# A change to a kernel

A Trainium2 kernel in Tile. Each change is traced through the code before it is run; then its result is given, and at the end why.

## The inputs

From the reference program:

~~~python
D_MODEL = 1024
BATCH = 1
SEQ = 1024
DEPTH = 2
N_EVEN = (DEPTH + 1) // 2
N_ODD = DEPTH // 2
DN_ALPHA = (2.0 * DEPTH) ** 0.25
DN_BETA = (8.0 * DEPTH) ** -0.25
RNN_WIDTH = D_MODEL // 2
RNN_HEADS = 8
RNN_HEAD_DIM = RNN_WIDTH // RNN_HEADS
CONV_WIDTH = 4
RG_C = 8.0
MLA_HEADS = 8
MLA_NOPE = 64
MLA_ROPE = 32
MLA_V = 64
MLA_Q_RANK = D_MODEL // 4
MLA_KV_RANK = D_MODEL // 8
MLA_WIDTH = MLA_HEADS * MLA_V
ROPE_THETA = 10000.0
Q_BLOCK = 128
AB_WIDTH = RNN_WIDTH + MLA_WIDTH
AB_IN = RNN_WIDTH + AB_WIDTH + MLA_Q_RANK + MLA_KV_RANK + MLA_ROPE
SSD_INNER = 2 * D_MODEL
SSD_HEAD_DIM = 64
SSD_HEADS = SSD_INNER // SSD_HEAD_DIM
SSD_GROUPS = 4
SSD_STATE = 128
SSD_CHUNK = 128
SSD_CONV_DIM = SSD_INNER + 2 * SSD_GROUPS * SSD_STATE
SSD_IN = SSD_INNER + SSD_CONV_DIM + SSD_HEADS
DEPTH_2 = 1
HEAD_DIM = 64
W_CONV = D_MODEL // 2
W_ATTN = D_MODEL - W_CONV
N_CONV_GROUPS = W_CONV // HEAD_DIM
N_ATTN_HEADS = W_ATTN // HEAD_DIM
CONV_K = 3
D_FF = 4 * D_MODEL
def setup_inputs(seed=0):
    out = dict(first_inputs(seed))
    for name, value in second_inputs(seed + 1).items():
        if name != "x":
            out[name + "_2"] = value
    return out
def setup_inputs(seed=0):
    import zlib
    import numpy as np
    out = dict(_drawn_inputs(seed))
    spreads = {}
    factors = {'ab_gate_a_b': 8.0,
     'ab_gate_x_b': 8.0,
     'mla_q_norm': 8.0,
     'mla_kv_norm': 8.0,
     'ssd_conv_b': 3.063,
     'g_ple_2': 39.678,
     'ab_conv_b': 2.729}
    for name, (base, spread) in spreads.items():
        noise = np.random.default_rng([zlib.crc32(name.encode()), seed]).standard_normal(out[name].shape)
        drawn = base * np.exp(spread * noise) if base else spread * noise
        out[name] = __import__('jax').numpy.asarray(drawn.astype(out[name].dtype))
    for name, factor in factors.items():
        out[name] = (out[name] * factor).astype(out[name].dtype)
    return out
~~~

## The kernel

This version passes the check below. Parts that the changes do not touch are left out, as marked.

~~~python
import math
from contextlib import ExitStack, contextmanager
import concourse.bass as bass
import concourse.tile as tile
from concourse import mybir
from concourse._compat import with_exitstack
F32 = mybir.dt.float32
F32R = mybir.dt.float32r
I32 = mybir.dt.int32
AF = mybir.ActivationFunctionType
A = mybir.AluOpType
AX = mybir.AxisListType
PSUM = bass.MemoryType.PSUM
T = 1024
D = 1024
HN = 512
NEG = -1.0e30
MARKS = []
OPT = dict(c1=0, DA=3, DC=3, NA=29, PA=8, HA=34,  NB=23, HB=7, SA='g', SC='g', FB=4, NP=11, NH=34, TA=3, TC=3)
ALPHA = 2.0 ** 0.5
MLA_SCALE = 96.0 ** -0.5
SB_SCALE = 64.0 ** -0.5
INV_FREQ = [
# ... lines 24 to 28 left out
VEC = {}
_VN = [("conv_w", 16), ("conv_b", 4), ("ga_b", 4), ("gx_b", 4), ("lam", 4), ("qn", 2), ("kvn", 1),
# ... lines 31 to 37 left out
NVEC = _o
class K:
    def __init__(self, ctx, tc, d, taps, stop):
# ... lines 41 to 44 left out
        self.cp = ctx.enter_context(tc.tile_pool(name="cp", bufs=1))
        self.wp = ctx.enter_context(tc.tile_pool(name="wp", bufs=3))
        self.dp = ctx.enter_context(tc.tile_pool(name="dp", bufs=1, space=bass.MemoryType.DRAM))
        cp = self.cp
        self.vec = cp.tile([128, NVEC], F32, name="vec")
        self.XH = [cp.tile([128, T], F32R, name=f"XH{k}") for k in range(8)]
        self.XL = [cp.tile([128, T], F32R, name=f"XL{k}") for k in range(8)]
        self.uid = 0
    @contextmanager
    def phase(self, ns, nh, nt=2, npv=0, tmp_p=False):
        self.ns, self.nh, self.nt, self.npv, self.tmp_p = ns, nh, nt, npv, tmp_p
        with ExitStack() as c:
            pool = lambda nm, **kw: c.enter_context(self.tc.tile_pool(name=self.nm(nm), bufs=1, reuse_waits="tile", **kw))
            self.ph = pool("ph")
            self.ap = pool("ap")
            self.pp = pool("pp", space=PSUM)
            yield
    def v(self, name, i=0, n=1):
        o, _ = VEC[name]
        return self.vec[:, o + i:o + i + n]
    def mark(self, s):
        MARKS.append((s, self.uid))
    def nm(self, s):
        self.uid += 1
        return f"{s}_{self.uid}"
    def tap(self, name, ap):
        if name in self.taps:
            self.nc.sync.dma_start(self.taps[name], ap)
    def P(self, nm, w=T):
        return self.ap.tile([128, w], F32, tag="P", bufs=self.ns, name=self.nm(nm))
    def R(self, nm):
        return self.ap.tile([128, T], F32R, tag="P", bufs=self.ns, name=self.nm(nm))
    def g(self):
        return self.pp.tile([128, T], F32, tag="g", bufs=2, name=self.nm("g"))
    def t1(self):
        return self.pp.tile([128, HN], F32, tag="t", bufs=self.nt, name=self.nm("t"))
    def u1(self):
        return self.pp.tile([128, HN], F32, tag="u", bufs=4 - self.nt - self.npv, name=self.nm("u"))
    @staticmethod
    def hs(t):
        return [t[:, 0:HN], t[:, HN:T]]
    def prs(self, hi, lo):
        return self.hs(hi), self.hs(lo)
    def pair(self, nm, sb):
        w0 = (2 * sb + 1) * 128
        if sb < 2:
            t = self.P(nm)
            return t[:, 0:w0], t[:, w0:2 * w0 + 128]
        return self.P(nm)[:, 0:w0], self.P(nm)[:, 0:w0 + 128]
    def spsum(self, how, W):
        if W <= HN and how != "g":
            return self.t1() if how == "t" else self.u1()
        return self.g()
    def X(self):
        return [self.prs(hi, lo) for hi, lo in zip(self.XH, self.XL)]
    def weights(self, ap, kt):
        nc = self.nc
        out = []
        for c in range(0, kt, 4):
            n = min(4, kt - c) * 128
            raw = self.wp.tile([128, HN], F32, tag="wr", bufs=3, name=self.nm("wr"))
            hi = self.wp.tile([128, HN], F32R, tag="wh", bufs=3, name=self.nm("wh"))
            lo = self.wp.tile([128, HN], F32R, tag="wl", bufs=3, name=self.nm("wl"))
            nc.sync.dma_start(raw[:, :n], ap[:, c * 128:c * 128 + n])
            nc.scalar.copy(hi[:, :n], raw[:, :n])
            nc.gpsimd.tensor_tensor(lo[:, :n], raw[:, :n], hi[:, :n].bitcast(F32), op=A.subtract)
            for j in range(n // 128):
                out.append((hi[:, j * 128:j * 128 + 128], lo[:, j * 128:j * 128 + 128]))
        return out
    def mm3(self, ps, w, a, start, stop):
        nc = self.nc
        nc.tensor.matmul(ps, w[0], a[0], start=start, stop=False)
        nc.tensor.matmul(ps, w[0], a[1], start=False, stop=False)
        nc.tensor.matmul(ps, w[1], a[0], start=False, stop=stop)
    def gemm(self, ps, w, act, n):
        kt = len(w)
        for k in range(kt):
            self.mm3(ps, w[k], (act[k][0][n], act[k][1][n]), k == 0, k == kt - 1)
    def gemm_full(self, ap, act, kt=None):
        w = self.weights(ap, kt or len(act))
        ps = self.g()
        self.gemm2(ps, w, act)
        return ps
    def halves(self, ws, act):
        out = [self.P("hv") for w in ws]
        for n in range(2):
            for o, w in zip(out, ws):
                ps = self.t1()
                self.gemm(ps, self.weights(w, len(act)), act, n)
                self.nc.scalar.copy(o[:, n * HN:n * HN + HN], ps)
        return out
    def gemm2(self, ps, w, act):
        kt = len(w)
        for k in range(kt):
            for n in range(2):
                s = slice(n * HN, n * HN + HN)
                self.mm3(ps[:, s], w[k], (act[k][0][n], act[k][1][n]), k == 0, k == kt - 1)
    def lo(self, eng, out, src, hi):
        eng.tensor_tensor(out, src, hi.bitcast(F32), op=A.subtract)
    def consts(self):
        nc, cp, d = self.nc, self.cp, self.d
        self.ident = cp.tile([128, 128], F32, name="ident")
        nc.sync.dma_start(self.ident, d["ident"])
        self.ident_r = cp.tile([128, 128], F32R, name="ident_r")
        nc.vector.tensor_copy(self.ident_r, self.ident)
        self.ones = cp.tile([128, 128], F32, name="ones")
        nc.vector.memset(self.ones, 1.0)
    def rstd_from(self, out, ps, scale, eps, times=1.0):
        nc, n = self.nc, out.shape[0]
        nc.scalar.preload_act_table_set("natural_log_exp_and_others")
        nc.scalar.activation(out, ps, AF.Ln, scale=scale, bias=self.eps_ap(eps)[:n])
        nc.scalar.activation(out, out, AF.Exp, scale=-0.5, bias=self.eps_ap(math.log(times))[:n] if times != 1.0 else 0.0)
    def eps_ap(self, eps):
        if not hasattr(self, "_eps"):
            self._eps = {}
        if eps not in self._eps:
            t = self.cp.tile([128, 1], F32, name=self.nm("eps"))
            self.nc.vector.memset(t, eps)
            self._eps[eps] = t
        return self._eps[eps]
    def rope_tables(self):
        nc = self.nc
        R = slice(64, 128)
        pi = self.ap.tile([128, T], I32, tag="P", bufs=self.ns, name="pos_i")
        nc.sync.dma_start(pi[R, :], self.d["pos"].partition_broadcast(64))
        fc = self.ph.tile([128, 2], F32, name="fc")
        nc.sync.dma_start(fc, self.d["fcol"])
        ang = self.P("ang")
        nc.vector.tensor_copy(ang[R], pi[R])
        nc.vector.tensor_scalar(ang[R], ang[R], fc[R, 0:1], None, op0=A.mult)
        kk = self.P("kk")
        nc.vector.tensor_scalar(kk[R], ang[R], 0.15915494309189535, 12582912.0, op0=A.mult, op1=A.add)
        nc.vector.tensor_scalar(kk[R], kk[R], -12582912.0, None, op0=A.add)
        c1 = 6.28125
        r1 = 2 * math.pi - c1
        c2 = math.floor(r1 * 2 ** 17) / 2 ** 17
        c3 = r1 - c2
        for c in (c1, c2, c3):
            nc.vector.scalar_tensor_tensor(ang[R], kk[R], -c, ang[R], op0=A.mult, op1=A.add)
        nc.vector.tensor_scalar(ang[R], ang[R], math.pi - 1e-6, -math.pi + 1e-6, op0=A.min, op1=A.max)
        cs = self.cs = self.P("cs")
        nc.vector.scalar_tensor_tensor(ang[64:96], ang[64:96], -1.0, ang[64:96], op0=A.mult, op1=A.max)
        hp = self.ph.tile([128, 1], F32, name="hp")
        nc.vector.memset(hp, math.pi / 2)
        nc.scalar.activation(cs[64:96], ang[64:96], AF.Sin, scale=-1.0, bias=hp[64:96])
        nc.scalar.activation(cs[96:128], ang[96:128], AF.Sin, scale=fc[96:128, 1:2])
    def start(self, wi):
        nc, P, R = self.nc, self.P, self.R
        ps = [self.hs(self.g()), self.hs(self.g()), [self.t1(), self.t1()], [self.u1(), self.u1()]]
        w = [(P("wr"), R("wh"), R("wl")) for m in range(4)]
        def wload(m, c):
            s = slice(c * HN, c * HN + HN)
            raw, hi, lo = (x[:, s] for x in w[m])
            nc.sync.dma_start(raw, wi[m][:, s])
            nc.scalar.copy(hi, raw)
            self.lo(nc.gpsimd, lo, raw, hi)
        def xload(k):
            raw = P("xr")
            nc.sync.dma_start(raw, self.d["xT"][k * 128:k * 128 + 128, :])
            nc.scalar.copy(self.XH[k], raw)
            self.lo(nc.vector, self.XL[k], raw, self.XH[k])
        wload(0, 0)
        xload(0)
        for m in range(1, 4):
            wload(m, 0)
        for k in range(1, 4):
            xload(k)
        for m in range(4):
            wload(m, 1)
        for k in range(4, 8):
            xload(k)
        X = self.X()
        for k in range(8):
            c = slice(k * 128, k * 128 + 128)
            for m in range(4):
                for n in range(2):
                    self.mm3(ps[m][n], (w[m][1][:, c], w[m][2][:, c]), (X[k][0][n], X[k][1][n]), k == 0, k == 7)
        return ps
    def phase_a(self):
        nc, v, P, R, d = self.nc, self.v, self.P, self.R, self.d
        wi = d["wa_in"]
        ps = self.start(wi)
        X = self.X()
# ... lines 228 to 232 left out
        RQ, RKV = P("RQ"), P("RKV")
        def evac(src, outs, gname):
            acc = None
            for i, p in enumerate(src):
                hi, lo = outs[i]
                sq = P("sq")
                for n in range(2):
# ... lines 240 to 242 left out
                    nc.scalar.activation(sq[:, s], p[n], AF.Square)
                if acc is not None:
                    nc.vector.tensor_tensor(sq, sq, acc, op=A.add)
                acc = sq
            return acc
        def norm(acc, rst, inv_n, times=1.0):
            for n in range(2):
                s = slice(n * HN, n * HN + HN)
                ps = self.t1()
                nc.tensor.matmul(ps, self.ones, acc[:, s], start=True, stop=True)
                self.rstd_from(rst[:, s], ps, inv_n, 1e-6, times)
# ... lines 254 to 263 left out
        self.krd = [self.dp.tile([32, T], F32, name=f"kr{y}d") for y in "hl"]
# ... lines 265 to 278 left out
        self.qd = [self.dp.tile([1024, T], F32, name=f"q{y}d") for y in "hl"]
        self.kd = [self.dp.tile([512, T], F32, name=f"k{y}d") for y in "hl"]
        def spill(ps, f, dst, k):
            x, hi, lo = P("x"), R("hi"), R("lo")
            nc.vector.tensor_tensor(x, ps, f, op=A.mult)
            nc.scalar.copy(hi, x)
            self.lo(nc.vector if k % 2 else nc.gpsimd, lo, x, hi)
            for a, b in zip(dst, (hi, lo)):
                nc.sync.dma_start(a[k * 128:k * 128 + 128, :], b.bitcast(F32))
# ... lines 288 to 298 left out
        self.ya = self.dp.tile([512, T], F32, name="ya")
        self.gd = self.dp.tile([512, T], F32, name="gd")
        for i in [4, 5, 6, 7, 0, 1, 2, 3]:
# ... lines 302 to 307 left out
            if i < 4:
                y = ys[i]
                nc.vector.scalar_tensor_tensor(y, y, 0.5, tg, op0=A.mult, op1=A.mult)
                nc.sync.dma_start(self.ya[i * 128:i * 128 + 128, :], y)
            else:
                nc.sync.dma_start(self.gd[i * 128 - 512:i * 128 - 384, :], tg)
        self.transposed_v(vf, self.XH)
    def rglru(self, X):
        nc, v, P, R, cp = self.nc, self.v, self.P, self.R, self.cp
        wi = self.d["wa_in"]
        hb = self.ph.tile([128, 8], F32, name="half_b")
        nc.vector.tensor_scalar(hb[:, 0:4], v("ga_b", 0, 4), 0.5, None, op0=A.mult)
        nc.vector.tensor_scalar(hb[:, 4:8], v("gx_b", 0, 4), 0.5, None, op0=A.mult)
        sp = self.ph.tile([128, 16], F32, name="sp")
# ... lines 322 to 325 left out
        nc.vector.tensor_tensor(sp[:, 0:4], sp[:, 0:4], sp[:, 8:12], op=A.add)
        nc.vector.tensor_scalar(sp[:, 4:8], sp[:, 0:4], 2.0, None, op0=A.mult)
        nc.vector.tensor_scalar(sp[:, 8:12], sp[:, 0:4], -4.0, None, op0=A.mult)
        wg = P("wg")
        wgh, wgl = R("wgh"), R("wgl")
        nc.sync.dma_start(wg, self.d["w_gate"])
        nc.scalar.copy(wgh, wg)
        self.lo(nc.gpsimd, wgl, wg, wgh)
        ys, st = [], {}
        def conv(i):
# ... lines 336 to 372 left out
    def transposed_v(self, vf, dst):
        nc = self.nc
        for kt in range(8):
            ps = self.t1()
            for p in range(4):
                nc.tensor.transpose(ps[:, p * 128:p * 128 + 128], vf[p][:, kt * 128:kt * 128 + 128], self.ident)
            o = dst[kt].rearrange("p (h c d) -> p h c d", h=8, c=2)
            s = ps.rearrange("p (h d) -> p h d", h=8)
            nc.scalar.copy(o[:, :, 0, :], s)
            self.lo(nc.vector, o[:, :, 1, :], s, o[:, :, 0, :])
    def av(self, h, sb, Pn, V, PT, out):
        nc = self.nc
        if sb % 2 == 0:
            self.pv = self.u1() if not self.npv else self.pp.tile([128, HN], F32, tag="pv", bufs=self.npv, name=self.nm("pv"))
        pv = self.pv[:, sb % 2 * 256:sb % 2 * 256 + 256]
        nk = 2 * sb + 2
        for k0 in range(0, nk, 2):
# ... lines 390 to 394 left out
            for j in range(2):
                for qi in range(2):
# ... lines 397 to 399 left out
                    nc.tensor.transpose(ps[:, c:c + 128], Pn[qi][:, (k0 + j) * 128:(k0 + j) * 128 + 128], self.ident)
            for x in [slice(0, 256), slice(384, 512)] if last else [slice(0, 512)]:
                y = slice(o + x.start, o + x.stop)
                nc.scalar.copy(th[:, y], ps[:, x])
                self.lo(nc.vector, tl[:, y], ps[:, x], th[:, y])
            for j in range(2):
                kt = k0 + j
                w = V[kt][:, h * 128:h * 128 + 128]
                c0 = 128 if kt == nk - 1 else 0
                s = slice(o + j * 256 + c0, o + j * 256 + 256)
                nc.tensor.matmul(pv[:, c0:256], w, th[:, s], start=kt == 0, stop=False)
                nc.tensor.matmul(pv[:, c0:256], w, tl[:, s], start=False, stop=kt == nk - 1)
        if sb % 2:
            tmp = self.ph.tile([64, HN], F32, tag="av", bufs=2, name=self.nm("avt"))
            nc.scalar.copy(tmp, self.pv[64:128])
            nc.vector.tensor_tensor(out, self.pv[0:64], tmp, op=A.add)
    def attend_a(self):
        nc, P, d = self.nc, self.P, self.d
        V = self.XH
        PT = [(self.XL[0], self.XL[1]), (self.XL[2], self.XL[3])]
        self.pt_i = 0
        m = P("m_raw")
        nc.sync.dma_start(m[:, :128], d["mask_le"])
        mask_le = self.ph.tile([128, 128], F32R, name="mask_le")
        nc.vector.tensor_copy(mask_le, m[:, :128])
        QH, QL = self.XL[4:6], self.XL[6:8]
        KH, KL = [[self.ph.tile([128, T], F32R, name=f"K{y}{i}") for i in range(2)] for y in "HL"]
# ... lines 427 to 432 left out
        def load(half, h):
            b = h % 2
            q, k = slice(half * HN, half * HN + HN), slice(0, half * HN + HN)
            for x in range(2):
                nc.sync.dma_start((QH, QL)[x][b][:, q].bitcast(F32), self.qd[x][h * 128:h * 128 + 128, q])
                nc.sync.dma_start((KH, KL)[x][b][0:64, k].bitcast(F32), self.kd[x][h * 64:h * 64 + 64, k])
        def scores(h, sb):
# ... lines 440 to 442 left out
            for i, p_ in zip((2 * sb, 2 * sb + 1), out):
                W = 128 * (i + 1)
                ps = self.spsum(OPT['SA'], W)
                q = (qh[:, i * 128:i * 128 + 128], ql[:, i * 128:i * 128 + 128])
                for c in range(0, W, HN):
                    e = min(W, c + HN)
                    last = e == W
                    self.mm3(ps[:, c:e], q, (kh[:, c:e], kl[:, c:e]), True, not last)
                    if last:
                        nc.tensor.matmul(ps[:, W - 128:W], self.ident_r, mask_le, start=False, stop=True)
                s_ = self.ph.tile([128, 2], F32, tag="st", bufs=8, name=self.nm("st"))
                m, r = s_[:, 0:1], s_[:, 1:2]
                nc.vector.reduce_max(m, ps[:, :W], axis=AX.X, negate=True)
                nc.scalar.activation(p_, ps[:, :W], AF.Exp, bias=m, accum_out=r)
                nc.vector.reciprocal(r, r)
                nc.gpsimd.tensor_tensor(p_, p_, r.to_broadcast([128, W]), op=A.mult)
            st[h, sb] = out
        def finish(h, sb):
            pr, j = divmod(h, 2)
            half = sb // 2
            if (half, pr) not in y:
                y[half, pr] = self.h("y")
            self.av(h, sb, st.pop((h, sb)), V, PT, y[half, pr][64 * j:64 * j + 64])
        act = [None] * 8
        def rnn_act(n):
            for i in range(4):
                x = self.h("ya")
                nc.sync.dma_start(x, self.ya[i * 128:i * 128 + 128, n * HN:n * HN + HN])
                hi, lo = self.split_h(x)
                act[i] = ([hi] * 2, [lo] * 2)
        def attn_act(n):
            for i in range(4):
                x, g = y[n, i], self.h("gt")
                nc.sync.dma_start(g, self.gd[i * 128:i * 128 + 128, n * HN:n * HN + HN])
                nc.vector.scalar_tensor_tensor(x, x, 0.5, g, op0=A.mult, op1=A.mult)
                hi, lo = self.split_h(x)
                act[4 + i] = ([hi] * 2, [lo] * 2)
        accs = []
        def out_m(n, m):
            t[m][n] = self.h("t")
            if m == 0:
                accs.append(self.h("acc"))
            self.out_part(n, m, d["wa_out"], act, d["xT"], t, ALPHA, accs[n], ps=self.u1() if n == 0 else self.t1())
        self.attend(load, scores, finish, rnn_act, attn_act, out_m, OPT['DA'])
        self.x1d = self.dp.tile([D, T], F32, name="x1d")
        for n in range(2):
# ... lines 489 to 495 left out
    def out_part(self, n, m, wd, act, res, t, alpha, acc=None, ps=None):
        nc = self.nc
        w = self.weights(wd[m], len(act))
        ps = ps or self.t1()
        self.gemm(ps, w, act, n)
        nc.sync.dma_start(t[m][n], res[m * 128:m * 128 + 128, n * HN:n * HN + HN])
        nc.vector.scalar_tensor_tensor(t[m][n], t[m][n], alpha, ps, op0=A.mult, op1=A.add)
        if acc is not None:
            if m == 1:
                nc.vector.tensor_tensor(acc, t[0][n], t[1][n], op=A.add)
            elif m:
                nc.vector.tensor_tensor(acc, acc, t[m][n], op=A.add)
    def h(self, nm, dt=F32):
        return self.ap.tile([128, HN], dt, tag="H", bufs=self.nh, name=self.nm(nm))
    def tmp(self, nm):
        return self.P(nm)[:, :HN] if self.tmp_p else self.h(nm)
    def layernorm(self, n, t, acc, gname, bname):
        nc, v = self.nc, self.v
        ps = self.u1()
        nc.tensor.matmul(ps, self.ones, acc, start=True, stop=True)
        a2 = self.tmp("a2")
        for m in range(8):
            nc.vector.scalar_tensor_tensor(t[m][n], ps, -1.0 / D, t[m][n], op0=A.mult, op1=A.add)
            if m == 0:
                nc.scalar.activation(a2, t[m][n], AF.Square)
            else:
                sq = self.tmp("sq")
                nc.scalar.activation(sq, t[m][n], AF.Square)
                nc.vector.tensor_tensor(a2, a2, sq, op=A.add)
        ps = self.u1()
        nc.tensor.matmul(ps, self.ones, a2, start=True, stop=True)
        self.rstd_from(a2, ps, 1.0 / D, 1e-5)
        for m in range(8):
            nc.vector.tensor_tensor(t[m][n], t[m][n], a2, op=A.mult)
            nc.scalar.activation(t[m][n], t[m][n], AF.Identity, scale=v(gname, m), bias=v(bname, m))
    def split_x(self, n, t):
        nc = self.nc
        s = slice(n * HN, n * HN + HN)
        for m in range(8):
            nc.scalar.copy(self.XH[m][:, s], t[m][n])
            self.lo(nc.vector, self.XL[m][:, s], t[m][n], self.XH[m][:, s])
    def phase_b(self):
        nc, v, P, R, cp, d = self.nc, self.v, self.P, self.R, self.cp, self.d
        X = self.X()
        wi = d["wb_in"]
        mask01 = self.ph.tile([128, 128], F32, name="mask01")
# ... lines 542 to 544 left out
        hw = self.ph.tile([128, 120], F32, name="hw")
# ... lines 546 to 548 left out
        ps = first.pop(0)
        H = slice(0, 32)
# ... lines 551 to 556 left out
        an = self.ph.tile([128, 1], F32, name="a_neg")
# ... lines 558 to 568 left out
        tm = self.ph.tile([128, 3, 256], F32, name="tm")
# ... lines 570 to 575 left out
        csd = self.dp.tile([8, 32, 128], F32, name="csd")
        ecd = self.dp.tile([8, 32, 128], F32, name="ecd")
        decd = self.dp.tile([32, 8], F32, name="decd")
# ... lines 579 to 581 left out
        ecl = self.ph.tile([32, 8], F32, name="ecl")
        nc.vector.tensor_copy(ecl, ecv[H, :, 127])
        nc.sync.dma_start(decd, ecl)
        dec = self.ph.tile([128, 32, 8], F32, name="dec")
        nc.sync.dma_start(dec, decd.partition_broadcast(128))
        self.yd = self.dp.tile([2 * D, T], F32, name="yd")
# ... lines 588 to 602 left out
        self.zd = self.dp.tile([2 * D, T], F32, name="zd")
        self.bcd = self.dp.tile([8 * 128, T], F32, name="bcd")
        def proj_bc(g, i):
            x = conv_silu(1 + 10 * g + i, 16 + 4 * i + g)
            k = 2 * g + i
            nc.sync.dma_start(self.bcd[k * 128:k * 128 + 128, :], x)
        def load_bc(g):
            for i in range(2):
                k = 2 * g + i
                x = P("bc")
                nc.sync.dma_start(x, self.bcd[k * 128:k * 128 + 128, :])
                bc.setdefault(g, []).append(x)
# ... lines 615 to 637 left out
        def proj_x(u, i):
            g, hg = divmod(u, 2)
            xs.setdefault(u, []).append(conv_silu(1 + 10 * g + 2 + 4 * hg + i, 4 * g + 2 * hg + i))
        def proj_z(u, i):
            g, hg = divmod(u, 2)
            ps = self.gemm_full(wi[1 + 10 * g + 4 + 4 * hg + i], X)
            o = P("z")
            nc.scalar.activation(o, ps, AF.Tanh, scale=0.5)
            nc.vector.scalar_tensor_tensor(o, o, 1.0, ps, op0=A.add, op1=A.mult)
            k = 2 * u + i
            nc.sync.dma_start(self.zd[k * 128:k * 128 + 128, :], o)
        hst, stg = {}, {}
        def stage1(u, cpair):
# ... lines 651 to 671 left out
            L = P("L")
# ... lines 673 to 688 left out
            for c in range(2):
# ... lines 690 to 695 left out
                hn = self.ph.tile([128, 256], F32, tag="hs", bufs=2, name=self.nm("hs"))
                q = pst[:, c * 256:c * 256 + 256]
                if c0 + c:
                    dv = dec[:, h0:h0 + 4, c0 + c][:, :, None].to_broadcast([128, 4, 64])
                    nc.vector.tensor_tensor(hn.rearrange("p (h d) -> p h d", h=4), hst[u][0].rearrange("p (h d) -> p h d", h=4), dv, op=A.mult)
                    nc.vector.tensor_tensor(hn, hn, q, op=A.add)
                else:
                    nc.vector.tensor_copy(hn, q)
                hh = self.ph.tile([128, 256], F32R, tag="hh", bufs=4, name=self.nm("hh"))
                hl = self.ph.tile([128, 256], F32R, tag="hl", bufs=4, name=self.nm("hl"))
# ... lines 706 to 709 left out
        def stage2(u, cpair):
# ... lines 711 to 718 left out
            for c in range(2):
                if prev[c]:
                    hh, hl = prev[c]
                    s = slice((c0 + c) * 128, (c0 + c) * 128 + 128)
                    for p in range(2):
                        q = slice(p * 128, p * 128 + 128)
                        self.mm3(poff[:, c * 256 + p * 128:c * 256 + p * 128 + 128], (hh[:, q], hl[:, q]), (ch[:, s], cl[:, s]), True, True)
            et = self.h("et")
            ev = et.rearrange("p (c q l) -> p c q l", c=2, q=2)
            for j in range(2):
                for p in range(2):
                    nc.sync.dma_start(ev[64 * j:64 * j + 64, :, p, :], ecd[c0:c0 + 2, h0 + 2 * p + j, :].partition_broadcast(64))
            zt = self.h("zt")
            zv = zt.rearrange("p (q x) -> p q x", q=2)
            nc.sync.dma_start(zv, self.zd[u * 256:u * 256 + 256, cols].rearrange("(q p) x -> p q x", q=2))
            if c0:
                nc.vector.tensor_tensor(et, et, poff, op=A.mult)
            else:
                nc.vector.memset(et[:, 0:256], 0.0)
                nc.vector.tensor_tensor(et[:, 256:], et[:, 256:], poff[:, 256:], op=A.mult)
            for p in range(2):
                nc.vector.scalar_tensor_tensor(ev[:, :, p, :], xt[p][:, cols].rearrange("p (c l) -> p c l", c=2), v("d_skip", 4 * g + 2 * hg + p),
                                               ev[:, :, p, :], op0=A.mult, op1=A.add)
            for c in range(2):
                pd = self.u1()
                for p in range(2):
                    q = slice(c * 256 + p * 128, c * 256 + p * 128 + 128)
                    s = slice(c * HN + p * 256, c * HN + p * 256 + 256)
                    self.mm3(pd[:, p * 256:p * 256 + 256], (Xh[:, q], Xl[:, q]), (Lh[:, s], Ll[:, s]), True, True)
                pv = pd.rearrange("p (q j l) -> p q j l", q=2, j=2)
                for j in range(2):
# ... lines 750 to 754 left out
            nc.sync.dma_start(self.yd[u * 256:u * 256 + 256, cols].rearrange("(q p) x -> p q x", q=2), zv)
            if g not in acc2:
                acc2[g] = P("acc2")
            sq = et
# ... lines 759 to 771 left out
        self.rsd = self.dp.tile([4, T], F32, name="rsd")
# ... lines 773 to 790 left out
        self.x1p = self.dp.tile([D, T], F32, name="x1p")
        act = []
        def part(m):
            t = P("t")
            nc.sync.dma_start(t, self.x1d[m * 128:m * 128 + 128, :])
            ps = self.g()
            self.gemm2(ps, self.weights(d["wb_out"][m][:, 0:1024], 8), act)
            nc.vector.scalar_tensor_tensor(t, t, ALPHA, ps, op0=A.mult, op1=A.add)
            nc.sync.dma_start(self.x1p[m * 128:m * 128 + 128, :], t)
# ... lines 800 to 820 left out
    def y_act(self, k, hi, lo):
        nc, v = self.nc, self.v
        if k % 4 == 0:
            self.rs = self.P("rs")
            nc.sync.dma_start(self.rs, self.rsd[k // 4:k // 4 + 1, :].partition_broadcast(128))
        y = self.P("yl")
        nc.sync.dma_start(y, self.yd[k * 128:k * 128 + 128, :])
        nc.vector.scalar_tensor_tensor(y, y, v("snorm", k), self.rs, op0=A.mult, op1=A.mult)
        nc.scalar.copy(hi, y)
        self.lo(nc.gpsimd, lo, y, hi)
        return self.prs(hi, lo)
    def finish_b(self):
        nc, v = self.nc, self.v
        act = [self.y_act(8 + k, self.R("yh"), self.R("yl")) for k in range(4)]
        t = [self.hs(self.P("t")) for m in range(8)]
        for n in range(2):
            s = slice(n * HN, n * HN + HN)
            r = self.h("rs")
            nc.sync.dma_start(r, self.rsd[3:4, s].partition_broadcast(128))
            for k in range(12, 16):
                y = self.h("yl")
                nc.sync.dma_start(y, self.yd[k * 128:k * 128 + 128, s])
                nc.vector.scalar_tensor_tensor(y, y, v("snorm", k), r, op0=A.mult, op1=A.mult)
                hi, lo = self.XH[k - 12][:, s], self.XL[k - 12][:, s]
                nc.scalar.copy(hi, y)
                self.lo(nc.gpsimd, lo, y, hi)
                if n == 0:
                    act.append(self.prs(self.XH[k - 12], self.XL[k - 12]))
        for n in range(2):
            s = slice(n * HN, n * HN + HN)
            acc = self.h("acc")
            for m in range(8):
                self.out_part(n, m, [self.d["wb_out"][i][:, 1024:2048] for i in range(8)], act, self.x1p, t, 1.0, acc)
            self.layernorm(n, t, acc, "ln2_g", "ln2_b")
            for m in range(8):
                nc.sync.dma_start(self.x2d[m * 128:m * 128 + 128, s], t[m][n])
                if f"x2_{m}" in self.taps:
                    nc.sync.dma_start(self.taps[f"x2_{m}"][:, s], t[m][n])
            self.rms_split(n, t, "g_mix")
    def rms_split(self, n, t, gname):
        nc, v = self.nc, self.v
        s = slice(n * HN, n * HN + HN)
        r = self.rms(n, t)
        for m in range(8):
            x = self.tmp("x")
            nc.vector.tensor_tensor(x, t[m][n], r, op=A.mult)
            nc.scalar.mul(self.XH[m][:, s], x, v(gname, m))
            nc.vector.scalar_tensor_tensor(self.XL[m][:, s], x, v(gname, m), self.XH[m][:, s].bitcast(F32), op0=A.mult, op1=A.subtract)
# ... lines 869 to 878 left out
        ps = self.u1()
        nc.tensor.matmul(ps, self.ones, a2, start=True, stop=True)
# ... lines 881 to 884 left out
        ps = self.u1()
# ... lines 886 to 895 left out
    def split_h(self, y):
        hi, lo = self.h("hh", F32R), self.h("hl", F32R)
        self.nc.scalar.copy(hi, y)
        self.lo(self.nc.gpsimd, lo, y, hi)
        return hi, lo
    def selectors(self):
        self.sel = self.ph.tile([128, 32], F32, name=self.nm("sel"))
        self.nc.sync.dma_start(self.sel, self.d["sel"])
        self.selT = self.ph.tile([8, 512], F32, name=self.nm("selT"))
        self.nc.sync.dma_start(self.selT, self.d["selT"])
    def project_c(self):
        nc, v, P, R, d = self.nc, self.v, self.P, self.R, self.d
        X = self.X()
        wi = d["wc_in"]
        self.selectors()
        self.cvd = self.dp.tile([512, T], F32, name="cvd")
        cc, xc = [P("cc") for i in range(4)], [P("xc") for i in range(4)]
        for n in range(2):
            s = slice(n * HN, n * HN + HN)
            for i in range(4):
                for j in range(3):
                    w = self.weights(wi[3 * i + j], 8)
                    ps = self.t1()
                    self.gemm(ps, w, X, n)
                    if j == 0:
                        nc.scalar.copy(cc[i][:, s], ps)
                    elif j == 1:
                        nc.vector.tensor_tensor(cc[i][:, s], cc[i][:, s], ps, op=A.mult)
                        nc.scalar.mul(xc[i][:, s], cc[i][:, s], v("conv2_w", 8 + i))
                        for k in range(2):
                            lo, e = max(n * HN, 2 - k), n * HN + HN
                            nc.vector.scalar_tensor_tensor(xc[i][:, lo:e], cc[i][:, lo - 2 + k:e - 2 + k], v("conv2_w", 4 * k + i), xc[i][:, lo:e], op0=A.mult, op1=A.add)
                    else:
                        nc.vector.tensor_tensor(xc[i][:, s], xc[i][:, s], ps, op=A.mult)
        cv = xc
        vf = []
        for p in range(4):
            ps = self.gemm_full(wi[12 + p], X)
            x = P("vf")
            nc.scalar.copy(x, ps)
            vf.append(x)
            if p in (1, 3):
                n = p // 2
                s = slice(n * HN, n * HN + HN)
                self.group_norm([x[:, s] for x in cv], "g_conv")
                for i in range(4):
                    nc.sync.dma_start(self.cvd[i * 128:i * 128 + 128, s], cv[i][:, s])
        self.qkd = [[self.dp.tile([512, T], F32, name=f"{x}{y}d") for y in "hl"] for x in "qk"]
        for p in range(4):
            for x in range(2):
                ps = self.gemm_full(wi[16 + 4 * x + p], X)
                hi, lo = R("qh"), R("ql")
                nc.scalar.copy(hi, ps)
                self.lo(nc.vector, lo, ps, hi)
                for dst, src in zip(self.qkd[x], (hi, lo)):
                    nc.sync.dma_start(dst[p * 128:p * 128 + 128, :], src.bitcast(F32))
        self.transposed_v(vf, self.XH)
    def attend_c(self):
        nc, v, P, R, d = self.nc, self.v, self.P, self.R, self.d
        self.selectors()
        m = P("m_raw")
        nc.sync.dma_start(m[:, :128], d["mask_lt"])
        mask_lt = self.ph.tile([128, 128], F32R, name="mask_lt")
        nc.vector.tensor_copy(mask_lt, m[:, :128])
        zero = self.ph.tile([128, 1], F32, name="zero")
        nc.vector.memset(zero, 0.0)
        V = self.XH
        PT = [(self.XL[0], self.XL[1]), (self.XL[2], self.XL[3])]
        self.pt_i = 0
        kl = self.ph.tile([128, T], F32R, name="kl")
# ... lines 966 to 968 left out
        def load(half, h):
            a, b = rows(h)
            r = slice(64 * h, 64 * h + 64)
            qst, khh = self.XL[4 + h % 2], self.XL[6 + h % 2]
            (qh, ql), (kh, klo) = self.qkd
            q, k = slice(half * HN, half * HN + HN), slice(0, half * HN + HN)
            for dst, src, c in ((qst[a], qh, q), (khh[a], kh, k), (khh[b], kh, k), (qst[b], ql, q), (kl[a], klo, k)):
                nc.sync.dma_start(dst[:, c].bitcast(F32), src[r, c])
        def scores(h, sb):
# ... lines 978 to 980 left out
            for i, sg, kp in zip((2 * sb, 2 * sb + 1), out, self.pair("kp", sb)):
                W = 128 * (i + 1)
                ps = self.spsum(OPT['SC'], W)
                qc = slice(i * 128, i * 128 + 128)
                for c in range(0, W, HN):
                    e = min(W, c + HN)
                    last = e == W
                    nc.tensor.matmul(ps[:, c:e], qst[:, qc], khh[:, c:e], start=True, stop=False)
                    nc.tensor.matmul(ps[:, c:e], qst[a, qc], kl[a, c:e], start=False, stop=not last)
                    if last:
                        nc.tensor.matmul(ps[:, W - 128:W], self.ident_r, mask_lt, start=False, stop=True)
                nc.scalar.activation(sg, ps[:, :W], AF.Sigmoid, scale=SB_SCALE)
                if i % 2 == OPT.get("kp", 1):
                    nc.scalar.activation(kp, ps[:, :W], AF.Sigmoid, scale=-SB_SCALE)
                else:
                    nc.vector.tensor_scalar(kp, sg, -1.0, 1.0, op0=A.mult, op1=A.add)
                rv = kp[:, ::-1]
# ... lines 998 to 1000 left out
        def finish(h, sb):
            pr, j = divmod(h, 2)
            half = sb // 2
            if (half, pr) not in y:
                y[half, pr] = self.h("y")
            self.av(h, sb, st.pop((h, sb)), V, PT, y[half, pr][64 * j:64 * j + 64])
        act = [None] * 8
        def conv_act(n):
            for i in range(4):
                x = self.h("cv")
                nc.sync.dma_start(x, self.cvd[i * 128:i * 128 + 128, n * HN:n * HN + HN])
                hi, lo = self.split_h(x)
                act[i] = ([hi] * 2, [lo] * 2)
        def attn_act(n):
            ys = [y[n, p] for p in range(4)]
            self.group_norm(ys, "g_attn")
            for i in range(4):
                hi, lo = self.split_h(ys[i])
                act[4 + i] = ([hi] * 2, [lo] * 2)
        def out_m(n, m):
            t[m][n] = self.h("t")
            self.out_part(n, m, d["wc_out"], act, self.x2d, t, 1.0, ps=self.u1() if n == 0 else self.t1())
        self.attend(load, scores, finish, conv_act, attn_act, out_m, OPT['DC'])
        for n in range(2):
            self.rms_split(n, t, "g_mlp")
# ... lines 1026 to 1051 left out
    def phase_d(self, t):
        nc, d, P = self.nc, self.d, self.P
        X = self.X()
        nch = 8
        def up(c):
            new = lambda nm: self.hs(self.R(nm)) if c % 2 else [self.h(nm, F32R), self.h(nm, F32R)]
            hid = [(new("hh"), new("hl")) for j in range(4)]
            def evac(j, halves, ps, q):
                nc.scalar.activation(q, ps, AF.Relu)
                nc.vector.scalar_tensor_tensor(q, ps, 0.0, q, op0=A.max, op1=A.mult)
                for i, n in enumerate(halves):
                    hi, lo = hid[j][0][n], hid[j][1][n]
                    nc.scalar.copy(hi, q[:, i * HN:i * HN + HN])
                    self.lo(nc.gpsimd, lo, q[:, i * HN:i * HN + HN], hi)
            if c == 0:
                for n in range(2):
                    for j in range(4):
                        w = self.weights(d["w_up"][j], 8)
                        ps = self.t1()
                        self.gemm(ps, w, X, n)
                        evac(j, [n], ps, P("q")[:, :HN])
            else:
                for j in range(4):
                    ps = self.gemm_full(d["w_up"][4 * c + j], X)
                    evac(j, [0, 1], ps, P("q"))
            return hid
        nxt = up(0)
        for c in range(nch):
            hid = nxt
            if c < nch - 1:
                nxt = up(c + 1)
                for m in range(8):
                    ps = self.gemm_full(d["w_down"][c * 8 + m], hid)
                    for n in range(2):
                        nc.vector.tensor_tensor(t[m][n], t[m][n], ps[:, n * HN:n * HN + HN], op=A.add)
            else:
                for n in range(2):
                    for m in range(8):
                        w = self.weights(d["w_down"][c * 8 + m], 4)
                        ps = self.t1()
                        self.gemm(ps, w, hid, n)
                        nc.vector.tensor_tensor(t[m][n], t[m][n], ps, op=A.add)
                    self.rms_split(n, t, "g_ple")
    def phase_e(self, t, out):
        nc, v, P, R, d = self.nc, self.v, self.P, self.R, self.d
        X = self.X()
        p = []
        for k in range(2):
            raw, hi, lo = P("p"), R("ph"), R("pl")
            nc.sync.dma_start(raw, d["pT"][k * 128:k * 128 + 128, :])
            nc.scalar.copy(hi, raw)
            self.lo(nc.gpsimd, lo, raw, hi)
            p.append(self.prs(hi, lo))
        for n in range(2):
# ... lines 1106 to 1119 left out
                nc.scalar.mul(t[m][n], t[m][n], v("g_fin", m))
                nc.sync.dma_start(out[m * 128:m * 128 + 128, s], t[m][n])
    def run(self, out):
        with self.phase(OPT['NA'], 0):
            self.phase_a()
        self.mark("proj_a")
        with self.phase(OPT['PA'], OPT['HA'], OPT['TA'], 0, OPT.get('tp', True)):
            self.attend_a()
        self.mark("out_a")
        self.x2d = self.dp.tile([D, T], F32, name="x2d")
        with self.phase(OPT['NB'], OPT['HB']):
            self.phase_b()
            self.mark("ssd")
            self.finish_b()
            self.mark("out_b")
            self.project_c()
        self.mark("proj_c")
        with self.phase(OPT['NP'], OPT['NH'], OPT.get('TC',2), OPT.get('VC',0), OPT.get('tp', True)):
            t = self.attend_c()
            self.mark("attn_c")
            self.phase_d(t)
            self.mark("mlp")
            self.phase_e(t, out)
        self.mark("ple")
def _cols(a):
    return a.reshape(-1, 128).T
def _mt(w, kt=None):
    k, m = w.shape
    return w.reshape(k // 128, 128, m // 128, 128).transpose(2, 1, 0, 3).reshape(m // 128, 128, k)
# ... lines 1149 to 1160 left out
    def gates(g):
        out = []
        for t in range(4):
            b = np.zeros((128, 128), f)
            b[:64, :64], b[64:, 64:] = g[2 * t], g[2 * t + 1]
            out.append(b)
        return out
# ... lines 1168 to 1185 left out
    rs = np.ones((32, T), f)
# ... lines 1187 to 1227 left out
def tile_kernel(ctx, tc, d, out, taps=None):
    k = K(ctx, tc, d, taps or {}, None)
    k.run(out)
def kernel(**inputs):
    import numpy as np
    import concourse.bacc as bacc
    from concourse.bass_utils import run_bass_kernel_spmd
    arrays = _layout(inputs)
    nc = bacc.Bacc("TRN2", target_bir_lowering=False, num_devices=1)
    d = {n: nc.dram_tensor(n, x.shape, mybir.dt.from_np(x.dtype), kind="ExternalInput").ap() for n, x in arrays.items()}
    out = nc.dram_tensor("outT", (D, T), F32, kind="ExternalOutput").ap()
    with tile.TileContext(nc, schedule_with_timeline_sim=True) as tc:
        tile_kernel(tc, d, out)
    r = run_bass_kernel_spmd(nc, [arrays], core_ids=[0])
    return np.ascontiguousarray(np.asarray(r.results[0]["outT"]).T)[None]
~~~

## The check

Each version is built for the chip and then run in the instruction-level simulator with its race detector on. The run must end, and the outputs must be finite and agree with the reference within bounds. A version can fail by a data race, a semaphore race, a deadlock, NaN or inf, wrong values, a read of memory that it has not written, or a refusal by the build. The simulator fills memory that was never written with NaN and refuses most reads of bytes that still belong to an earlier tile. Tile gives a tile its slot at its first write; tiles of one tag take their slots in the order in which the code first writes them, while other ready work may be reordered; a deadlock over slots is found when the kernel is built.

## Change 1, to the kernel above

~~~diff
--- before.py
+++ after.py
@@ -16,7 +16,7 @@
 HN = 512
 NEG = -1.0e30
 MARKS = []
-OPT = dict(c1=0, DA=3, DC=3, NA=29, PA=8, HA=34,  NB=23, HB=7, SA='g', SC='g', FB=4, NP=11, NH=34, TA=3, TC=3)
+OPT = dict(c1=1, DA=3, DC=3, NA=26, XA=3, PA=8, HA=32, EA=3,  NB=23, HB=3, EB=4, SA='g', SC='g', FB=4, NP=11, NH=34, EC=0, TA=3, TC=3)
 ALPHA = 2.0 ** 0.5
 MLA_SCALE = 96.0 ** -0.5
 SB_SCALE = 64.0 ** -0.5
@@ -51,8 +51,9 @@
         self.XL = [cp.tile([128, T], F32R, name=f"XL{k}") for k in range(8)]
         self.uid = 0
     @contextmanager
-    def phase(self, ns, nh, nt=2, npv=0, tmp_p=False):
-        self.ns, self.nh, self.nt, self.npv, self.tmp_p = ns, nh, nt, npv, tmp_p
+    def phase(self, ns, nh, nd=0, ne=0, nt=2, npv=0, tmp_p=False):
+        self.ns, self.nh, self.nd, self.ne = ns, nh, nd, ne
+        self.nt, self.npv, self.tmp_p = nt, npv, tmp_p
         with ExitStack() as c:
             pool = lambda nm, **kw: c.enter_context(self.tc.tile_pool(name=self.nm(nm), bufs=1, reuse_waits="tile", **kw))
             self.ph = pool("ph")
@@ -72,6 +73,12 @@
             self.nc.sync.dma_start(self.taps[name], ap)
     def P(self, nm, w=T):
         return self.ap.tile([128, w], F32, tag="P", bufs=self.ns, name=self.nm(nm))
+    def D(self, nm):
+        return self.ap.tile([128, T], F32, tag="D", bufs=self.nd, name=self.nm(nm))
+    def E(self, nm):
+        if not self.ne:
+            return self.h(nm)
+        return self.ap.tile([128, HN], F32, tag="E", bufs=self.ne, name=self.nm(nm))
     def R(self, nm):
         return self.ap.tile([128, T], F32R, tag="P", bufs=self.ns, name=self.nm(nm))
     def g(self):
@@ -165,7 +172,7 @@
     def rope_tables(self):
         nc = self.nc
         R = slice(64, 128)
-        pi = self.ap.tile([128, T], I32, tag="P", bufs=self.ns, name="pos_i")
+        pi = self.ap.tile([128, T], I32, tag="D", bufs=self.nd, name="pos_i")
         nc.sync.dma_start(pi[R, :], self.d["pos"].partition_broadcast(64))
         fc = self.ph.tile([128, 2], F32, name="fc")
         nc.sync.dma_start(fc, self.d["fcol"])
@@ -191,15 +198,16 @@
     def start(self, wi):
         nc, P, R = self.nc, self.P, self.R
         ps = [self.hs(self.g()), self.hs(self.g()), [self.t1(), self.t1()], [self.u1(), self.u1()]]
-        w = [(P("wr"), R("wh"), R("wl")) for m in range(4)]
+        w = [(R("wh"), R("wl")) for m in range(4)]
         def wload(m, c):
             s = slice(c * HN, c * HN + HN)
-            raw, hi, lo = (x[:, s] for x in w[m])
+            raw = self.wp.tile([128, HN], F32, tag="wr", bufs=3, name=self.nm("wr"))
+            hi, lo = (x[:, s] for x in w[m])
             nc.sync.dma_start(raw, wi[m][:, s])
             nc.scalar.copy(hi, raw)
             self.lo(nc.gpsimd, lo, raw, hi)
         def xload(k):
-            raw = P("xr")
+            raw = self.D("xr")
             nc.sync.dma_start(raw, self.d["xT"][k * 128:k * 128 + 128, :])
             nc.scalar.copy(self.XH[k], raw)
             self.lo(nc.vector, self.XL[k], raw, self.XH[k])
@@ -218,7 +226,7 @@
             c = slice(k * 128, k * 128 + 128)
             for m in range(4):
                 for n in range(2):
-                    self.mm3(ps[m][n], (w[m][1][:, c], w[m][2][:, c]), (X[k][0][n], X[k][1][n]), k == 0, k == 7)
+                    self.mm3(ps[m][n], (w[m][0][:, c], w[m][1][:, c]), (X[k][0][n], X[k][1][n]), k == 0, k == 7)
         return ps
     def phase_a(self):
         nc, v, P, R, d = self.nc, self.v, self.P, self.R, self.d
@@ -326,7 +334,7 @@
         nc.vector.tensor_tensor(sp[:, 0:4], sp[:, 0:4], sp[:, 8:12], op=A.add)
         nc.vector.tensor_scalar(sp[:, 4:8], sp[:, 0:4], 2.0, None, op0=A.mult)
         nc.vector.tensor_scalar(sp[:, 8:12], sp[:, 0:4], -4.0, None, op0=A.mult)
-        wg = P("wg")
+        wg = self.D("wg")
         wgh, wgl = R("wgh"), R("wgl")
         nc.sync.dma_start(wg, self.d["w_gate"])
         nc.scalar.copy(wgh, wg)
@@ -418,7 +426,7 @@
         V = self.XH
         PT = [(self.XL[0], self.XL[1]), (self.XL[2], self.XL[3])]
         self.pt_i = 0
-        m = P("m_raw")
+        m = self.E("m_raw")
         nc.sync.dma_start(m[:, :128], d["mask_le"])
         mask_le = self.ph.tile([128, 128], F32R, name="mask_le")
         nc.vector.tensor_copy(mask_le, m[:, :128])
@@ -466,13 +474,13 @@
         act = [None] * 8
         def rnn_act(n):
             for i in range(4):
-                x = self.h("ya")
+                x = self.E("ya")
                 nc.sync.dma_start(x, self.ya[i * 128:i * 128 + 128, n * HN:n * HN + HN])
                 hi, lo = self.split_h(x)
                 act[i] = ([hi] * 2, [lo] * 2)
         def attn_act(n):
             for i in range(4):
-                x, g = y[n, i], self.h("gt")
+                x, g = y[n, i], self.E("gt")
                 nc.sync.dma_start(g, self.gd[i * 128:i * 128 + 128, n * HN:n * HN + HN])
                 nc.vector.scalar_tensor_tensor(x, x, 0.5, g, op0=A.mult, op1=A.mult)
                 hi, lo = self.split_h(x)
@@ -498,8 +506,9 @@
         w = self.weights(wd[m], len(act))
         ps = ps or self.t1()
         self.gemm(ps, w, act, n)
-        nc.sync.dma_start(t[m][n], res[m * 128:m * 128 + 128, n * HN:n * HN + HN])
-        nc.vector.scalar_tensor_tensor(t[m][n], t[m][n], alpha, ps, op0=A.mult, op1=A.add)
+        r = self.E("res") if self.ne else t[m][n]
+        nc.sync.dma_start(r, res[m * 128:m * 128 + 128, n * HN:n * HN + HN])
+        nc.vector.scalar_tensor_tensor(t[m][n], r, alpha, ps, op0=A.mult, op1=A.add)
         if acc is not None:
             if m == 1:
                 nc.vector.tensor_tensor(acc, t[0][n], t[1][n], op=A.add)
@@ -723,12 +732,12 @@
                     for p in range(2):
                         q = slice(p * 128, p * 128 + 128)
                         self.mm3(poff[:, c * 256 + p * 128:c * 256 + p * 128 + 128], (hh[:, q], hl[:, q]), (ch[:, s], cl[:, s]), True, True)
-            et = self.h("et")
+            et = self.E("et")
             ev = et.rearrange("p (c q l) -> p c q l", c=2, q=2)
             for j in range(2):
                 for p in range(2):
                     nc.sync.dma_start(ev[64 * j:64 * j + 64, :, p, :], ecd[c0:c0 + 2, h0 + 2 * p + j, :].partition_broadcast(64))
-            zt = self.h("zt")
+            zt = self.E("zt")
             zv = zt.rearrange("p (q x) -> p q x", q=2)
             nc.sync.dma_start(zv, self.zd[u * 256:u * 256 + 256, cols].rearrange("(q p) x -> p q x", q=2))
             if c0:
@@ -835,10 +844,10 @@
         t = [self.hs(self.P("t")) for m in range(8)]
         for n in range(2):
             s = slice(n * HN, n * HN + HN)
-            r = self.h("rs")
+            r = self.E("rs")
             nc.sync.dma_start(r, self.rsd[3:4, s].partition_broadcast(128))
             for k in range(12, 16):
-                y = self.h("yl")
+                y = self.E("yl")
                 nc.sync.dma_start(y, self.yd[k * 128:k * 128 + 128, s])
                 nc.vector.scalar_tensor_tensor(y, y, v("snorm", k), r, op0=A.mult, op1=A.mult)
                 hi, lo = self.XH[k - 12][:, s], self.XL[k - 12][:, s]
@@ -953,7 +962,7 @@
     def attend_c(self):
         nc, v, P, R, d = self.nc, self.v, self.P, self.R, self.d
         self.selectors()
-        m = P("m_raw")
+        m = self.E("m_raw")
         nc.sync.dma_start(m[:, :128], d["mask_lt"])
         mask_lt = self.ph.tile([128, 128], F32R, name="mask_lt")
         nc.vector.tensor_copy(mask_lt, m[:, :128])
@@ -1007,7 +1016,7 @@
         act = [None] * 8
         def conv_act(n):
             for i in range(4):
-                x = self.h("cv")
+                x = self.E("cv")
                 nc.sync.dma_start(x, self.cvd[i * 128:i * 128 + 128, n * HN:n * HN + HN])
                 hi, lo = self.split_h(x)
                 act[i] = ([hi] * 2, [lo] * 2)
@@ -1097,7 +1106,7 @@
         X = self.X()
         p = []
         for k in range(2):
-            raw, hi, lo = P("p"), R("ph"), R("pl")
+            raw, hi, lo = self.D("p") if self.nd else P("p"), R("ph"), R("pl")
             nc.sync.dma_start(raw, d["pT"][k * 128:k * 128 + 128, :])
             nc.scalar.copy(hi, raw)
             self.lo(nc.gpsimd, lo, raw, hi)
@@ -1120,21 +1129,21 @@
                 nc.scalar.mul(t[m][n], t[m][n], v("g_fin", m))
                 nc.sync.dma_start(out[m * 128:m * 128 + 128, s], t[m][n])
     def run(self, out):
-        with self.phase(OPT['NA'], 0):
+        with self.phase(OPT['NA'], 0, OPT['XA']):
             self.phase_a()
         self.mark("proj_a")
-        with self.phase(OPT['PA'], OPT['HA'], OPT['TA'], 0, OPT.get('tp', True)):
+        with self.phase(OPT['PA'], OPT['HA'], 0, OPT['EA'], OPT['TA'], 0, True):
             self.attend_a()
         self.mark("out_a")
         self.x2d = self.dp.tile([D, T], F32, name="x2d")
-        with self.phase(OPT['NB'], OPT['HB']):
+        with self.phase(OPT['NB'], OPT['HB'], 0, OPT['EB']):
             self.phase_b()
             self.mark("ssd")
             self.finish_b()
             self.mark("out_b")
             self.project_c()
         self.mark("proj_c")
-        with self.phase(OPT['NP'], OPT['NH'], OPT.get('TC',2), OPT.get('VC',0), OPT.get('tp', True)):
+        with self.phase(OPT['NP'], OPT['NH'], 0, OPT['EC'], OPT.get('TC',2), 0, True):
             t = self.attend_c()
             self.mark("attn_c")
             self.phase_d(t)
~~~

### Trace

1. Hunks in order.
   - `OPT`: c1 0 to 1, NA 29 to 26 with XA=3, HA 34 to 32 with EA=3, HB 7 to 3 with EB=4, EC=0.
   - `phase`: two parameters, `nd` and `ne`, go in before `nt`.
   - New `D()` ([128,T], tag "D") and `E()` ([128,HN], tag "E", falling back to `h()` if `ne` is 0).
   - `rope_tables`: `pi` moves from P to D.
   - `start`: raw weights move to `wp` tag "wr", `w[m]` becomes a pair, and `xr` moves to D.
   - `mm3` call: indices 1,2 become 0,1.
   - `rglru`: `wg` moves to D.
   - `attend_a`: `m_raw`, `ya` and `gt` move to E.
   - `out_part`: the residual lands in E "res", and `t[m][n]` is first written by the vector engine.
   - `stage2`: `et` and `zt` move to E. `finish_b`: `rs` and `yl` move to E.
   - `attend_c`: `m_raw` and `cv` go through `E`. `phase_e`: `p` takes D only if `nd` is set.
   - `run`: four calls rewritten.

2. Positional arguments.
   - `(NA, 0, XA)` gives nd=3, ne=0, nt=2.
   - `(PA, HA, 0, EA, TA, 0, True)` gives ne=3, nt=3, npv=0.
   - `(NB, HB, 0, EB)` gives ne=4, nt=2.
   - The last gives ne=0, nt=TC=3.
   - `nt`, `npv` and `tmp_p` keep their old values, so the PSUM counts for "t" and "u" do not move.
   - A method `D` does not hide the global `D` inside methods, so `-1.0 / D` and `[D, T]` still read 1024.

3. `start`, by hand.
   - `wload(0,0)` takes a 2 KiB "wr" tile, loads columns 0 to 511, copies to `hi` and subtracts into `lo`.
   - Eight such tiles pass through three slots. The fourth waits for the GpSimd subtraction of the first, which needs no later tile.
   - The matmul at k=0 reads `w[m][0][:, 0:128]` and `w[m][1][:, 0:128]`, now hi and lo. At k=7 it reads columns 896 to 1023, from `wload(m,1)`.
   - `xload` cycles eight D tiles through three slots, each freed by `self.lo(nc.vector, ...)`. The indices agree with the new pair.

4. Other D uses.
   - `pi` is I32 [128,T], the same size; rows 64:128 are loaded and only `pi[R]` is read.
   - `wg` is written by its DMA, then read by a ScalarE copy and by GpSimd, all in SBUF.
   - `self.D("p") if self.nd else P("p")` binds before the comma, so phase E still unpacks three tiles, with P.
   - Does P suffice at 26? Four raw weights, eight `xr`, `pi` and `wg` left the tag. The rest of the peak lies in left-out lines of `phase_a`, `rglru` and `conv`, so it cannot be totalled.

5. H in `attend_a`, the hard count.
   - At the end of half 1 these are needed: `t` of half 0 (8), `acc` 0 (1), the activation hi/lo tiles of half 1 (16), `t` of half 1 (8) and `acc` 1 (1). That is 34, the old HA exactly.
   - Now HA is 32. At `t[6][1]` the live tiles are 8 + 1 + 16 + 6 + 1 = 32, so its first write finds no slot.
   - Does that lock?

6. Following it.
   - The first write of `t[6][1]` is now `scalar_tensor_tensor(t[m][n], r, alpha, ps, ...)`, no longer the DMA.
   - It waits for some H tile to go. The 16 activation tiles go after the matmuls of m=7.
   - Those need weights (free after m=6's matmuls) and a "t" PSUM slot. Of three, m=6 holds one; those of m=4 and m=5 are free after their own vector operations.
   - The residuals of m=6 and m=7 need two of three E slots. Nothing there waits on `t[6][1]`.
   - So m=7's matmuls run, 16 slots come back, and the write goes ahead. `ps=self.u1() if n == 0 else self.t1()` and the E residual close the question.

7. Earlier H points.
   - During `out_m(0, m)` there are 16 activations, 8 `t`, 1 `acc` and at most 4 `y` of half 1: 29, under 32.
   - The new activations of half 1 wait for the old ones, freed by earlier matmuls.
   - `layernorm` takes its temporaries from P, since `tmp_p` is True. The order inside `attend` is left out.

8. E order in `attend_a`: one `m_raw`, then `ya`, `gt` and `res` tiles.
   - Each has one consumer: the mask copy, `split_h`, the gate multiply, or the residual add.
   - `ya` of half 1 may hold E slots while `split_h` waits for H, but the residuals of half 0 were written earlier in E order. No E tile waits on a later one.

9. `out_part` operands.
   - `r` and `t` are SBUF and `ps` is the one PSUM input. The Trainium skill's PSUM page allows VectorE at most one PSUM tensor input.
   - All start at partition 0. The DMA fills all [128,512] of `r` before it is read. With ne=0, `r` is `t[m][n]` as before.

10. Phase B.
   - `et` and `zt` take two E tiles a call, so four slots cover two calls; both are fully written (`ev` by four DMAs over j and p, `zt` by one).
   - In `finish_b` one `rs` lives beside passing `yl` tiles. A second `rs` and its `yl` tiles fit in four slots.
   - H at 3: `acc`, `a2` and `sq` make three. `acc` ends at its matmul, and each `sq` ends at its add into `a2`. In `rms_split`, `r` plus a passing `x` need two.
   - `group_norm`, `rms` and `stage1` are partly left out and may hold more; no printed line shows it.

11. `attend_c`: `E("m_raw")` and `E("cv")` become `h()`. `m_raw` is a [128,512] tile, freed by the copy into `mask_lt`. This adds one passing H tile at the start, long before the peak.

12. Space. Phases A, B and C keep their tag totals or are unchanged. `attend_a` goes from 34 to 35 tiles of 2048 bytes.
   - Persistent, as printed: XH/XL 65536, `wp` 9 × 2048 = 18432, three constants 1536; 85504.
   - Tags: 32768 + 65536 + 6144 = 104448.
   - `ph`: mask 512, K tiles 16384, `st` 8 × 32 = 256, `av` 4096; 21248.
   - Total 211200 against about 212992 (208 KiB on the Trainium skill's SBUF page), leaving 1792 for `vec`, the eps tiles and left-out lines.
   - The unchanged last phase fits with P 45056 and H 69632, plus `kl` 4096, `av` 4096, `selT` 2048, `sel` 128, the mask 512 and `zero` 32: 211104 with the persistent part. The same `vec` and eps sit beside it, so `attend_a` is only 96 printed bytes larger. Tight, but no printed line exceeds the limit.

13. `c1=1` in OPT: no printed line reads it; the local `c1` in `rope_tables` is separate.

14. Weighing. No printed line fails. The riskiest place is the write of `t[6][1]` with 32 H slots taken, closed by m=7's matmuls not depending on it. Remaining risk is slot or space exhaustion in left-out lines: P at 26, H at 3, and the few hundred bytes in `attend_a`. The forecast is a pass.

Verdict before the run: it passes the check (chance of passing: 80 in 100).

### Result

The version passed the check.

## Why change 1 passed

A near version deadlocked:

~~~text
DeadlockException: Deadlock detected!
Tile hl_3005_16971 (needed by I-17307, InstTensorTensor from kernel.py::148) is waiting for a slot of tag 'H' of pool 'ap_2467' (bufs=31); all of that tag's slots are held by hh_2990_16956, hh_2991_16957, hh_2994_16960, hh_2995_16961, hh_2998_16964, hh_2999_16965, hh_3002_16968, hh_3003_16969, hl_2992_16958, hl_2993_16959, hl_2996_16962, hl_2997_16963, hl_3000_16966, hl_3001_16967, hl_3004_16970, t_2650_15243, t_2680_15420, t_2711_15598, t_2741_15775, t_2772_15953, t_2802_16125, t_2827_16274, t_2845_16398, t_2884_16508, t_2893_16549, t_2902_16590, t_2911_16631, t_2920_16672, t_2929_16713, t_29 [cut]
[cut]
~~~

From that version to this one:

~~~diff
--- before.py
+++ after.py
@@ -17,5 +17,5 @@
 NEG = -1.0e30
 MARKS = []
-OPT = dict(c1=1, DA=3, DC=3, NA=26, XA=3, PA=8, HA=32, EA=3,  NB=23, HB=3, EB=4, SA='g', SC='g', FB=4, NP=11, NH=31, EC=3, TA=3, TC=3)
+OPT = dict(c1=1, DA=3, DC=3, NA=26, XA=3, PA=8, HA=32, EA=3,  NB=23, HB=3, EB=4, SA='g', SC='g', FB=4, NP=11, NH=34, EC=0, TA=3, TC=3)
 ALPHA = 2.0 ** 0.5
 MLA_SCALE = 96.0 ** -0.5
@@ -77,4 +77,6 @@
         return self.ap.tile([128, T], F32, tag="D", bufs=self.nd, name=self.nm(nm))
     def E(self, nm):
+        if not self.ne:
+            return self.h(nm)
         return self.ap.tile([128, HN], F32, tag="E", bufs=self.ne, name=self.nm(nm))
     def R(self, nm):
@@ -505,5 +507,5 @@
         ps = ps or self.t1()
         self.gemm(ps, w, act, n)
-        r = self.E("res")
+        r = self.E("res") if self.ne else t[m][n]
         nc.sync.dma_start(r, res[m * 128:m * 128 + 128, n * HN:n * HN + HN])
         nc.vector.scalar_tensor_tensor(t[m][n], r, alpha, ps, op0=A.mult, op1=A.add)
~~~

The tightest slot count that the near version's run exposes is in `phase_d`, on tag 'H' of the last phase. Chunk 0 of `up` takes `[self.h(nm, F32R), self.h(nm, F32R)]` for `hh` and `hl` of four `j`: 16 tiles. The 16 `t[m][n]` from `attend_c` stay live throughout, because every down-projection adds into them, so 32 slots are needed at once. `NH=34` supplies them; odd chunks use `R`, tag "P", instead.

The near version had `NH=31, EC=3`. Its message names that place: the waiting `hl_3005` is the last of four groups of two `hh` and two `hl`, and 8 `hh` and 7 `hl` hold 15 slots. The other 16 of 31 are very likely all `t`; the list is cut. The `hl` tiles go only after down matmuls, which need the missing one, and no `t` is finished. The message states the deadlock; the need for 32 comes from the code.

A separate E residual can delay a `t`'s first write, but cannot shorten its life through `phase_d`. With `EC=0`, the fallback `return self.h(nm)` and `r = self.E("res") if self.ne else t[m][n]` restore the earlier use of H, apart from the brief `m_raw`. In `attend_a`, 32 suffices because the late `t` writes wait only for activations that `m=7` releases.

On a chip. No chip run of this version is shown, and a pass in the simulator leaves that open.

The trace in hindsight. The forecast was right. Steps 5 and 6 decided it: 34 H tiles against 32 in `attend_a`, and the late write of `t[6][1]`, which the matmuls of `m=7` do not need. The recount of that holds, as do the space sums in step 12 (211200, 211104, a difference of 96). The gap is that `phase_d` was never counted: step 11 says "long before the peak" without giving the peak, 16 plus 16 against 34. The pass settles the doubts of steps 4, 7, 10 and 12 for the build: P at 26, the order inside `attend`, H at 3, and the bytes of `vec` and the left-out lines. Those steps rested partly on lines left out.

To carry over. When a change resizes a tag or moves some of its tiles to another tag, count that tag's live tiles in every part of the phase that shares the pool, here `phase_d` as well as the attention code, and ask whether the tile that waits can be freed by work that does not need it.
